# A change to a kernel

A Trainium2 kernel in raw Bass. Each change is traced through the code before it is run; then its result is given, and at the end why.

## The inputs

From the reference program:

~~~python
D_MODEL = 1024
BATCH = 1
SEQ = 1024
DEPTH = 2
GRID_W = 64
CTX_LEN = 256
HEAD_DIM = 64
GROUP_HEADS = 4
GROUP_WIDTH = GROUP_HEADS * HEAD_DIM
N_MIXERS = 4
MIX_WIDTH = N_MIXERS * GROUP_WIDTH
KV_HEADS = 2
KV_GROUPS = GROUP_HEADS // KV_HEADS
KV_WIDTH = KV_HEADS * HEAD_DIM
GDN_CONV = 3
GDN_CHUNK = 64
HGRN_CHUNK = 16
Q_BLOCK = 128
WINDOW = 128
ROPE_THETA = 10000.0
D_FF = 2816
FFN_CONV = 3
N_MOD = 6
EPS = 1e-6
NEG = -1e30
F32 = jnp.float32
IN_SIZES = (
    3 * GROUP_WIDTH,
    GROUP_WIDTH,
    2 * GROUP_HEADS,
    2 * GROUP_HEADS,
    GROUP_WIDTH,
    2 * KV_WIDTH,
    GROUP_WIDTH,
    2 * KV_WIDTH,
    GROUP_WIDTH,
    2 * GROUP_WIDTH,
    GROUP_WIDTH,
    GROUP_WIDTH,
)
IN_WIDTH = sum(IN_SIZES)
kernel_name = 'hybrid_parallel_heads_dit_block'
_drawn_inputs = setup_inputs
def setup_inputs(seed: int = 0) -> dict:
    key = jax.random.key(seed)
    ks = jax.random.split(key, 25)
    def normal(k, shape, scale):
        return jax.random.normal(k, shape, F32) * scale
    def gain(k, shape):
        return 1.0 + 0.05 * jax.random.normal(k, shape, F32)
    dt = jnp.exp(jax.random.uniform(ks[14], (DEPTH, 2, GROUP_HEADS), F32, math.log(1e-3), math.log(1e-1)))
    return {
        'x': normal(ks[0], (BATCH, SEQ, D_MODEL), 1.0),
        'c': normal(ks[1], (BATCH, D_MODEL), 1.0),
        'ctx': normal(ks[2], (BATCH, CTX_LEN, D_MODEL), 1.0),
        'c_ctx': normal(ks[3], (D_MODEL,), 1.0),
        'ada_w': normal(ks[4], (DEPTH, D_MODEL, N_MOD * D_MODEL), D_MODEL ** -0.5),
        'ada_b': normal(ks[5], (DEPTH, N_MOD * D_MODEL), 0.02),
        'norm_pre_mix': gain(ks[6], (DEPTH, D_MODEL)),
        'norm_post_mix': gain(ks[7], (DEPTH, D_MODEL)),
        'norm_pre_ffn': gain(ks[8], (DEPTH, D_MODEL)),
        'norm_post_ffn': gain(ks[9], (DEPTH, D_MODEL)),
        'w_in': normal(ks[10], (DEPTH, D_MODEL, IN_WIDTH), D_MODEL ** -0.5),
        'w_out': normal(ks[11], (DEPTH, MIX_WIDTH, D_MODEL), MIX_WIDTH ** -0.5),
        'gdn_conv_w': normal(ks[12], (DEPTH, GDN_CONV, 3 * GROUP_WIDTH), GDN_CONV ** -0.5),
        'gdn_a_log': jnp.log(jax.random.uniform(ks[13], (DEPTH, 2, GROUP_HEADS), F32, 1.0, 16.0)),
        'gdn_dt_bias': dt + jnp.log(-jnp.expm1(-dt)),
        'gdn_norm': gain(ks[15], (DEPTH, HEAD_DIM)),
        'attn_q_norm': gain(ks[16], (DEPTH, HEAD_DIM)),
        'attn_k_norm': gain(ks[17], (DEPTH, HEAD_DIM)),
        'swa_sink': normal(ks[18], (DEPTH, GROUP_HEADS), 0.5),
        'hgrn_lb_raw': normal(ks[19], (DEPTH, 2, GROUP_WIDTH), 0.5),
        'hgrn_norm': gain(ks[20], (DEPTH, HEAD_DIM)),
        'ffn_w_up': normal(ks[21], (DEPTH, D_MODEL, 2 * D_FF), D_MODEL ** -0.5),
        'ffn_conv_w': normal(ks[22], (DEPTH, FFN_CONV, 2 * D_FF), FFN_CONV ** -0.5),
        'ffn_conv_b': normal(ks[23], (DEPTH, 2 * D_FF), 0.02),
        'ffn_w_down': normal(ks[24], (DEPTH, D_FF, D_MODEL), D_FF ** -0.5),
    }
def setup_inputs(seed=0):
    import zlib
    import numpy as np
    out = dict(_drawn_inputs(seed))
    spreads = {}
    factors = {'gdn_norm': 2.953,
     'attn_q_norm': 8.0,
     'attn_k_norm': 8.0,
     'swa_sink': 59.076,
     'hgrn_lb_raw': 7.213,
     'hgrn_norm': 2.904,
     'ffn_conv_b': 4.096}
    for name, (base, spread) in spreads.items():
        noise = np.random.default_rng([zlib.crc32(name.encode()), seed]).standard_normal(out[name].shape)
        drawn = base * np.exp(spread * noise) if base else spread * noise
        out[name] = jnp.asarray(drawn.astype(out[name].dtype))
    for name, factor in factors.items():
        out[name] = (out[name] * factor).astype(out[name].dtype)
    return out
~~~

## The kernel

This version passes the check below. Parts that the changes do not touch are left out, as marked.

~~~python
from contextlib import ExitStack
import numpy as np
import concourse.bass as bass
from concourse import mybir
ALU = mybir.AluOpType
ACT = mybir.ActivationFunctionType
F32 = mybir.dt.float32
F32R = mybir.dt.float32r
U32 = mybir.dt.uint32
BF16 = mybir.dt.bfloat16
AX_X = mybir.AxisListType.X
P = 128
# ... lines 13 to 19 left out
KD = D_MODEL // P
# ... lines 21 to 143 left out
        self.sem, self.base = sem, 0
    def at(self, n):
        return self.base + n
# ... lines 147 to 195 left out
def modulation_blocks(dve, k, w, block, n, own):
    for q in range(n):
        for s in range(2):
            ins = dve.tensor_tensor_reduce(k.scratch[:, :], w[:, q, :], k.cact[:, s, :], 1.0, 0.0, ALU.mult, ALU.add,
# ... lines 200 to 203 left out
    dve.tensor_tensor(k.all_mods[:, bass.ds(block, n), :], k.dots[:, 0:n, :],
                      widen(k.ada_b[:, bass.ds(block, n)], 2), ALU.add).then_inc(own, 1)
    dve.wait_ge(own, 1)
    dve.sem_inc(own, -1)
def combine_gain(dve, k, layer, m, own):
    part = k.all_mods[:, (layer * N_MOD + m) * KD:(layer * N_MOD + m + 1) * KD, :]
    col = {1: V_PRE_MIX, 4: V_PRE_FFN, 2: V_POST_MIX, 5: V_POST_FFN}[m]
    if m in (1, 4):
        dve.tensor_scalar(part, part, 1.0, None, ALU.add).then_inc(own, 1)
# ... lines 213 to 226 left out
class Norm:
    def __init__(self, k, st, n, m_shift, m_scale, sq, acc, r, ps, spill=None, ada=None):
# ... lines 229 to 232 left out
        self.scaled, self.hi_dve, self.hi_pool = (k.sem(st, s) for s in ("scaled", "round_dve", "round_pool"))
# ... lines 234 to 254 left out
    def scalar(self, act, between):
# ... lines 256 to 280 left out
        for t in range(KD):
            act.wait_ge(self.scaled, 1)
            act.sem_inc(self.scaled, -1)
# ... lines 284 to 295 left out
    def vector(self, dve, between):
        k, n, acc, r, own = self.k, self.n, self.acc, self.r, self.own_v
        if self.ada is not None:
            for t in range(KD):
# ... lines 300 to 303 left out
                else:
                    ins = dve.tensor_tensor(acc[:, 0:n], acc[:, 0:n], self.sq[:, t % 2, 0:n], ALU.add)
# ... lines 306 to 319 left out
        if self.ada is not None:
# ... lines 321 to 323 left out
            dve.tensor_tensor(k.all_mods[:, 0:N_FIRST, :], self.ada_turned[:, 0:2 * N_FIRST].rearrange("p (n s) -> p n s", s=2),
                              widen(k.ada_b[:, 0:N_FIRST], 2), ALU.add).then_inc(own, 1)
# ... lines 326 to 333 left out
        def scale(t):
            dve.tensor_tensor(k.h[:, t, 0:n], k.xT[:, t, 0:n], self.ps[:, 0:n], ALU.mult).then_inc(self.scaled, 1)
# ... lines 336 to 394 left out
def input_projection_phase(k, a, layer):
    with k.phase() as st:
# ... lines 397 to 453 left out
        def taps(dve, s, tile, n):
# ... lines 455 to 457 left out
            for lo, hi in conv_parts(n):
                dve.scalar_tensor_tensor(out[:, s, lo + 1:hi], x[:, lo:hi - 1], k.vec(V_GCONV + j), out[:, s, lo + 1:hi],
                                         ALU.mult, ALU.add).then_inc(tap_done.sem, 1)
            for e, (lo, hi) in enumerate(conv_parts(n)):
                dve.wait_ge(tap_done.sem, tap_done.at(first + e + 1))
                dve.scalar_tensor_tensor(out[:, s, lo:hi - 1], x[:, lo + 1:hi], k.vec(V_GCONV + 12 + j), out[:, s, lo:hi - 1],
                                         ALU.mult, ALU.add).then_inc(side_done.sem, 1)
# ... lines 465 to 653 left out
def gdn_rows_phase(k, qkv, bg):
    with k.phase() as st:
# ... lines 656 to 667 left out
        with k.nc.Block() as block:
# ... lines 669 to 699 left out
            def _(dve):
# ... lines 701 to 718 left out
                dve.tensor_tensor(lin[g, :], lin[g, :], soft[g, :], ALU.add).then_inc(decay_sum.sem, 1)
# ... lines 720 to 746 left out
def gdn_mixer_phase(k, qkv, bg_rows, out, with_ctx):
    with k.phase() as st:
# ... lines 749 to 759 left out
        last = [bg_rows[:, 2 * P * d:2 * P * (d + 1)].rearrange("q (r a f) -> q r a f", r=2, a=2) for d in range(2)]
# ... lines 761 to 769 left out
        after = k.sb(st, "after", [P, 2, NT, H])
# ... lines 771 to 846 left out
        with k.nc.Block() as block:
# ... lines 848 to 1249 left out
            def _(dve):
# ... lines 1251 to 1287 left out
                def first_level(f, d):
# ... lines 1289 to 1292 left out
                    dve.tensor_tensor(Ti[d][f % 2][:, :, :],
                                      DT[:, 2 * P * d:2 * P * (d + 1)].rearrange("q (h f) -> q h f", h=H),
                                      by_head(eye), ALU.add).then_inc(ti_done[d].sem, 1)
# ... lines 1296 to 1303 left out
                def product_level(i, l, d):
# ... lines 1305 to 1308 left out
                    dve.tensor_tensor(T_, split_a(bank_pair(L[d], 2 * P, P)), T_, ALU.add).then_inc(ti_done[d].sem, 1)
                def new_values(b, s, d):
# ... lines 1311 to 1315 left out
                    dve.tensor_tensor(vn[d][half[r], :, :, :].rearrange("q p a f -> q p (a f)"),
                                      bank_pair(KK, 2 * P + P * d, P)[half[r], :, :],
                                      u[d][half[r], :, :, :].rearrange("q p a f -> q p (a f)"), ALU.add)\
                        .then_inc(vn_done[d].sem, 1)
                def new_state(b, s):
# ... lines 1321 to 1323 left out
                    for d in both:
# ... lines 1325 to 1327 left out
                        for a in both:
                            at = 512 * r + HD * a
                            ins = dve.scalar_tensor_tensor(state[:, d, a, :], state[:, d, a, :],
                                                           ecum[b % 2][:, d, a, end:end + 1], KK[:, at:at + HD],
                                                           ALU.mult, ALU.add)
                        ins.then_inc(state_done[d].sem, 1)
                def outputs(b):
# ... lines 1335 to 1339 left out
                    for d in both:
                        c = block_of(d, b)
                        place = out[:, :, c * P:(c + 1) * P]
                        dve.tensor_tensor(place, O[:, 2 * P * d:2 * P * (d + 1)].rearrange("q (a t) -> q a t", a=2), place,
                                          ALU.add).then_inc(o_added.sem, 1)
# ... lines 1345 to 1503 left out
def hgrn_mixer_phase(k, o, with_ctx):
    with k.phase() as st:
# ... lines 1506 to 1555 left out
        def adds(a, g):
            return [("add", a, d, g) for d in both]
        events = ([("diag", 0, e) for e in range(len(widths))] + lv(0, 0) + lv(0, 1) + lv(0, 2)
                  + [("diag", 1, e) for e in range(len(widths))] + lv(0, 3) + lv(0, 4) + lv(0, 5) + lv(1, 0)
                  + lv(1, 1) + adds(0, 0) + lv(1, 2) + adds(0, 1) + lv(1, 3) + [("out", 0, 0)] + lv(1, 4) + [("out", 0, 1)]
                  + lv(1, 5) + adds(1, 0) + [("add", 1, 0, 1)] + [("out", 1, g) for g in both])
# ... lines 1562 to 1564 left out
        def addition(a, d, g, r, i):
# ... lines 1566 to 1568 left out
            return place_of("add", a, d, g)[:, at:at + HD]
# ... lines 1570 to 1575 left out
        def wait_read(eng, *event):
# ... lines 1577 to 1583 left out
            elif kind == "add":
# ... lines 1585 to 1605 left out
        with k.nc.Block() as block:
# ... lines 1607 to 1678 left out
            def _(dve):
                def rows(a):
                    for d in both:
# ... lines 1682 to 1685 left out
                        dve.tensor_scalar(f[:, u, :], f[:, u, :], one_less, k.lb[:, u:u + 1], ALU.mult, ALU.add)\
                            .then_inc(rows_done.sem, 1)
                def start(a):
# ... lines 1689 to 1695 left out
                    dve.tensor_tensor(o[:, a, 0:n], kk[:, a, 0, 0:n], kk[:, a, 1, 0:n], ALU.add).then_inc(diag_in.sem, 1)
# ... lines 1697 to 1730 left out
                def scan(a, g):
                    dve.wait_ge(tots_done.sem, tots_done.at(6 * a + 6))
                    for j in range(10 * g, 10 * g + 10 - g):
                        for d in both:
# ... lines 1735 to 1740 left out
                            dve.scalar_tensor_tensor(states[a][:, d, j + 1, :], states[a][:, d, j, :],
                                                     tots[a][d][PAIRS - 1][:, chunk:chunk + 1],
                                                     addition(a, d, g, r, i), ALU.mult, ALU.add)\
                                .then_inc(state_done[d].sem, 1)
                def output(a, g):
# ... lines 1746 to 1750 left out
                    dve.tensor_tensor(place, place, src, ALU.add).then_inc(out_added.sem, 1)
# ... lines 1752 to 1759 left out
                for l in range(PAIRS - 1):
                    ins = dve.tensor_tensor(facing[:, l, :], k.const(C_PAIR + l * HD, HD),
                                            k.const(C_PAIR + (PAIRS + l) * HD, HD), ALU.add)
# ... lines 1763 to 1828 left out
            def _(pe):
# ... lines 1830 to 1871 left out
                def additions(a, d, g):
                    if (a, d, g) != (1, 1, 1):
                        take_place("add", a, d, g)
# ... lines 1875 to 1973 left out
class RowsAhead:
    def __init__(self, k, tiles, x, swapped, v):
        self.k, self.tiles, self.x, self.swapped, self.v = k, tiles, x, swapped, v
    def load(self, eng):
        k = self.k
        for j in range(3):
            rows = k.rows[self.tiles[j]]
# ... lines 1981 to 1983 left out
    def load_values(self, eng):
        eng.dma_start(self.v, self.k.rows[self.tiles[3]]).then_inc(self.k.v_ahead.sem, 16)
# ... lines 1986 to 1991 left out
def attention_rows_phase(k, rows, normed, extra, QA, QB, KA, KB, VO):
    with k.phase() as st:
# ... lines 1994 to 2008 left out
        with k.nc.Block() as block:
# ... lines 2010 to 2061 left out
            def _(dve):
# ... lines 2063 to 2078 left out
                def together(j):
                    dve.wait_ge(sin_done.sem, sin_done.at(j + 1))
                    dve.wait_ge(cos_done.sem, cos_done.at(j + 1))
                    dve.tensor_tensor(x[j][:, 0:SEQ], x[j][:, 0:SEQ], swapped[j][:, 0:SEQ], ALU.add).then_inc(added.sem, 1)
# ... lines 2083 to 2204 left out
def attention_phase(k, QA, QB, KA, KB, VO, oT_tile, window, with_ctx, ahead=None):
    with k.phase() as st:
# ... lines 2207 to 2241 left out
        with k.nc.Block() as block:
# ... lines 2243 to 2362 left out
            def _(dve):
# ... lines 2364 to 2389 left out
                def output(n):
                    b = blocks[n]
                    dve.wait_ge(pv_done.sem, pv_done.at(first_unit[n + 1]))
                    if window:
                        dve.wait_ge(sink_done.sem, sink_done.at(n + 1))
                        dve.tensor_tensor(share[:, n % 2, :], outs[n % 2][HD:P, 0:512], sinks[HD:P, n % 3, :],
                                          ALU.add).then_inc(den_done.sem, 1)
# ... lines 2397 to 2438 left out
def attention_groups(k, a, with_ctx):
    with k.phase() as st:
        QA, QB = (k.sb(st, n, [P, H, T], F32R) for n in ("QA", "QB"))
        KA, KB = (k.sb(st, n, [P, 2, T], F32R) for n in ("KA", "KB"))
        VO = k.sb(st, "VO", [P, 2, NT, P])
        assert k.nc.sbuf_base == k.table_at
        k.sb(st, "trig_place", [P, NC - N_MIX])
        extra = k.sb(st, "extra", [P, 3, T])
        full = full_rows(k, extra[:, 0, :])
        window = RowsAhead(k, (T_CK, T_CQ, T_CQ + 1, T_CV), [k.oT[:, t, :] for t in (0, 1, 4)],
                           [k.oT[:, 5, :], extra[:, 0, :], extra[:, 1, :]], extra[:, 2, :])
        attention_rows_phase(k, full, True, extra, QA, QB, KA, KB, VO)
        attention_phase(k, QA, QB, KA, KB, VO, 2, False, with_ctx, window)
        attention_rows_phase(k, window, False, extra, QA, QB, KA, KB, VO)
        attention_phase(k, QA, QB, KA, KB, VO, 4, True, with_ctx, DeltaQueriesAhead(k))
        k.table_ahead.base += 16
class Refresh:
    def __init__(self, k, segs, orders, m_gate, m_shift, m_scale, y, sq1, sq2, acc1, acc2, r1, r2, sums):
        self.k, self.segs, self.orders = k, segs, orders
        self.m_gate, self.m_shift, self.m_scale = m_gate, m_shift, m_scale
        self.y, self.sq1, self.sq2, self.acc1, self.acc2, self.r1, self.r2, self.sums = (
            y, sq1, sq2, acc1, acc2, r1, r2, sums)
        for m in self.names:
            k.mark(m)
    names = ("sq1_done acc1_done sum1_done ln1_done r1_done scaled x_added sq2_done acc2_done sum2_done ln2_done r2_done "
             "h_done hi_done lo_done").split()
    def mark(self, name):
        return self.k.mark(name)
    def mod(self, m, s, t):
        c = 1 if self.segs[s][0] >= SEQ else 0
        return self.k.mods[:, m * KD + t, c:c + 1]
    def cols(self, s):
        lo, w = self.segs[s]
        return slice(lo, lo + w)
    def square1(self, act, s, p, src):
        w = self.segs[s][1]
        sq1_done, acc1_done, sum1_done = (self.mark(m) for m in "sq1_done acc1_done sum1_done".split())
        if p == 0:
            if s >= 2:
                act.wait_ge(sum1_done.sem, sum1_done.at(s - 1))
            into = self.acc1[:, s % 2, 0:w]
        else:
            if s or p >= 3:
                act.wait_ge(acc1_done.sem, acc1_done.at(7 * s + max(p - 2, 0)))
            into = self.sq1[:, p % 2, 0:w]
        act.activation(into, src, ACT.Square).then_inc(sq1_done.sem, 1)
    def add1(self, dve, s, p):
        w = self.segs[s][1]
        sq1_done, acc1_done = self.mark("sq1_done"), self.mark("acc1_done")
        dve.wait_ge(sq1_done.sem, sq1_done.at(8 * s + p + 1))
        if p:
            acc = self.acc1[:, s % 2, 0:w]
            if p > 1:
                dve.wait_ge(acc1_done.sem, acc1_done.at(7 * s + p - 1))
            dve.tensor_tensor(acc, acc, self.sq1[:, p % 2, 0:w], ALU.add).then_inc(acc1_done.sem, 1)
    def sum1(self, pe, s):
        w = self.segs[s][1]
        acc1_done, sum1_done, ln1_done = self.mark("acc1_done"), self.mark("sum1_done"), self.mark("ln1_done")
        pe.wait_ge(acc1_done.sem, acc1_done.at(7 * s + 7))
        if s:
            pe.wait_ge(ln1_done.sem, ln1_done.at(s))
        pe.matmul(self.sums[0][:, 0:w], self.k.const(C_ONES), self.acc1[:, s % 2, 0:w], start=True, stop=True)\
            .then_inc(sum1_done.sem, 1)
    def ln1(self, act, s):
        w = self.segs[s][1]
        sum1_done, ln1_done, scaled = (self.mark(m) for m in "sum1_done ln1_done scaled".split())
        act.wait_ge(sum1_done.sem, sum1_done.at(s + 1))
        if s:
            act.wait_ge(scaled.sem, scaled.at(8 * s))
        act.activation(self.r1[:, 0:w], self.sums[0][:, 0:w], ACT.Ln, scale=1.0 / D_MODEL, bias=self.k.eps[:, 0:1])\
            .then_inc(ln1_done.sem, 1)
    def exp1(self, act, s):
        w = self.segs[s][1]
        ln1_done, r1_done = self.mark("ln1_done"), self.mark("r1_done")
        act.wait_ge(ln1_done.sem, ln1_done.at(s + 1))
        act.activation(self.r1[:, 0:w], self.r1[:, 0:w], ACT.Exp, scale=-0.5).then_inc(r1_done.sem, 1)
    def scale_y(self, dve, s, p):
        w, t = self.segs[s][1], self.orders[s][p]
        r1_done, scaled = self.mark("r1_done"), self.mark("scaled")
        dve.wait_ge(r1_done.sem, r1_done.at(s + 1))
# ... lines 2519 to 2530 stand in the diff
        act.wait_ge(x_added.sem, x_added.at(8 * s + p + 1))
        if p == 0:
            if s:
                act.wait_ge(sum2_done.sem, sum2_done.at(s))
            into = self.acc2[:, 0:w]
        else:
            if s or p >= 3:
                act.wait_ge(acc2_done.sem, acc2_done.at(7 * s + max(p - 2, 0)))
            into = self.sq2[:, p % 2, 0:w]
        act.activation(into, self.k.xT[:, t, self.cols(s)], ACT.Square).then_inc(sq2_done.sem, 1)
    def add2(self, dve, s, p):
        w = self.segs[s][1]
        sq2_done, acc2_done = self.mark("sq2_done"), self.mark("acc2_done")
        dve.wait_ge(sq2_done.sem, sq2_done.at(8 * s + p + 1))
        if p:
            if p > 1:
                dve.wait_ge(acc2_done.sem, acc2_done.at(7 * s + p - 1))
            dve.tensor_tensor(self.acc2[:, 0:w], self.acc2[:, 0:w], self.sq2[:, p % 2, 0:w], ALU.add)\
                .then_inc(acc2_done.sem, 1)
    def sum2(self, pe, s):
        w = self.segs[s][1]
        acc2_done, sum2_done, ln2_done = self.mark("acc2_done"), self.mark("sum2_done"), self.mark("ln2_done")
        pe.wait_ge(acc2_done.sem, acc2_done.at(7 * s + 7))
        if s:
            pe.wait_ge(ln2_done.sem, ln2_done.at(s))
        pe.matmul(self.sums[1][:, 0:w], self.k.const(C_ONES), self.acc2[:, 0:w], start=True, stop=True)\
            .then_inc(sum2_done.sem, 1)
    def factor2_of(self, s):
        w = self.segs[s][1]
        if self.segs[1][1] == 512:
            return self.acc1[:, 0, 256:256 + w] if s == 2 else self.r2[:, 0:w]
        at = 256 * (s % 2)
        return self.r2[:, at:at + w]
    def ln2(self, act, s):
        w = self.segs[s][1]
        sum2_done, ln2_done, h_done = (self.mark(m) for m in "sum2_done ln2_done h_done".split())
        act.wait_ge(sum2_done.sem, sum2_done.at(s + 1))
        if s:
            act.wait_ge(h_done.sem, h_done.at(8 * max(s - 1, 1)))
        act.activation(self.factor2_of(s), self.sums[1][:, 0:w], ACT.Ln, scale=1.0 / D_MODEL, bias=self.k.eps[:, 0:1])\
            .then_inc(ln2_done.sem, 1)
    def exp2(self, act, s):
        ln2_done, r2_done = self.mark("ln2_done"), self.mark("r2_done")
        act.wait_ge(ln2_done.sem, ln2_done.at(s + 1))
        act.activation(self.factor2_of(s), self.factor2_of(s), ACT.Exp, scale=-0.5).then_inc(r2_done.sem, 1)
    def factors(self, act, s):
        if s >= 1:
            self.ln1(act, s - 1)
        if s >= 2:
            self.ln2(act, s - 2)
        if s >= 1:
            self.exp1(act, s - 1)
        if s >= 2:
            self.exp2(act, s - 2)
    def scale_x(self, dve, s, t):
        r2_done, h_done = self.mark("r2_done"), self.mark("h_done")
        dve.wait_ge(r2_done.sem, r2_done.at(s + 1))
        dve.scalar_tensor_tensor(self.k.h[:, t, self.cols(s)], self.k.xT[:, t, self.cols(s)],
                                 self.mod(self.m_scale, s, t), self.factor2_of(s), ALU.mult, ALU.mult)\
            .then_inc(h_done.sem, 1)
    def upper(self, act, s, t):
        h_done, hi_done = self.mark("h_done"), self.mark("hi_done")
        act.wait_ge(h_done.sem, h_done.at(8 * s + t + 1))
        if s == 0 and self.segs[1][1] == 512 and t >= KD // 2:
            x_added = self.mark("x_added")
            act.wait_ge(x_added.sem, x_added.at(8 + KD // 2))
        act.activation(self.k.hi[:, t, self.cols(s)], self.k.h[:, t, self.cols(s)], ACT.Identity,
                       bias=self.mod(self.m_shift, s, t)).then_inc(hi_done.sem, 1)
    def lower(self, dve, s, t):
        hi_done, lo_done = self.mark("hi_done"), self.mark("lo_done")
        dve.wait_ge(hi_done.sem, hi_done.at(8 * s + t + 1))
        dve.scalar_tensor_tensor(self.k.lo[:, t, self.cols(s)], self.k.h[:, t, self.cols(s)],
                                 self.mod(self.m_shift, s, t), self.k.hi[:, t, self.cols(s)].bitcast(F32),
                                 ALU.add, ALU.subtract).then_inc(lo_done.sem, 1)
    def close(self):
        n = len(self.segs)
        for name in self.names:
            per = {"acc1_done": 7, "acc2_done": 7, "sum1_done": 1, "ln1_done": 1, "r1_done": 1, "sum2_done": 1,
                   "ln2_done": 1, "r2_done": 1}.get(name, 8)
            self.k.mark(name).base += per * n
# ... lines 2611 to 2618 left out
def mix_out_ffn_phase(k, a, layer, n):
    with k.phase() as st:
# ... lines 2621 to 2624 left out
        last = len(segs) - 1
        tiles = range(KD)
        orders = [list(tiles) if s % 2 == 0 else list(reversed(tiles)) for s in range(last + 1)]
# ... lines 2628 to 2663 left out
        instances = [(s, p, orders[s][p]) for s in range(last + 1) for p in tiles]
# ... lines 2665 to 2678 left out
        ref = Refresh(k, segs, orders, 2, 3, 4, mixed,
                      sq1, sq2, acc1, acc2, r1, r2, sums)
        sq1_done, x_added, lo_done = k.mark("sq1_done"), k.mark("x_added"), k.mark("lo_done")
# ... lines 2682 to 2714 left out
        def close_layer(sp):
            for t in tiles:
                sp.dma_start(k.h[:, t, 0:n], k.x_dram[:, t, 0:n]).then_inc(x_back.sem, 16)
            if layer == DEPTH - 1:
                for t in tiles:
# ... lines 2720 to 2735 left out
        def tensor_first_up(pe):
            pe.wait_ge(evicted.sem, evicted.at(end))
            for g, (lo, w) in enumerate(segs):
                if g == last - 1:
                    ref.sum2(pe, last)
# ... lines 2741 to 2838 left out
        def vector_up(dve):
            for u in range(FG):
                for s in range(2):
                    dve.wait_ge(centre_dve[s], 1)
                    dve.sem_inc(centre_dve[s], -1)
                    for lo, hi in parts:
                        dve.scalar_tensor_tensor(y[:, s, lo + 1:hi], ps[s][:, lo:hi - 1],
                                                 k.taps[:, s, 0:1], y[:, s, lo + 1:hi],
                                                 ALU.mult, ALU.add).then_inc(own["dve"], 1)
                        dve.wait_ge(own["dve"], 1)
                        dve.sem_inc(own["dve"], -1)
                        dve.scalar_tensor_tensor(y[:, s, lo:hi - 1], ps[s][:, lo + 1:hi],
                                                 k.taps[:, s, 2:3], y[:, s, lo:hi - 1],
                                                 ALU.mult, ALU.add).then_inc(own["dve"], 1)
# ... lines 2853 to 2856 left out
        def vector_down(dve, first=False, last_group=False):
            def add(o, src, lo, hi):
                if first:
                    ins = dve.tensor_copy(f[:, o, lo:hi], src)
                else:
                    ins = dve.tensor_tensor(f[:, o, lo:hi], src, f[:, o, lo:hi], ALU.add)
# ... lines 2863 to 2867 left out
            for o in range(KD):
                s = o % 2
                if o == 1:
                    dve.wait_ge(spare_dve, 1)
                    dve.sem_inc(spare_dve, -1)
                    add(o, spare[:, :], 0, SEQ)
                    dve.sem_inc(spare_free, 1)
                    if n > SEQ:
                        add(o, ps[1][:, SEQ:n], SEQ, n)
# ... lines 2877 to 2885 left out
                add(o, ps[s][:, 0:n], 0, n)
# ... lines 2887 to 2891 left out
        def add_square(dve, o):
# ... lines 2893 to 2897 left out
            dve.tensor_tensor(facc, facc, y[:, o % 2, 0:n], ALU.add).then_inc(facc_done.sem, 1)
        by_pool = (0, 2, 3, 5, 6)
        def close_rows(dve):
            dve.wait_ge(froot_done.sem, froot_done.at(1))
            dve.wait_ge(x_back.sem, x_back.at(16 * KD))
            for t in tiles:
# ... lines 2904 to 2908 left out
        def close_tile(dve, t):
# ... lines 2910 to 2912 left out
            dve.tensor_tensor(f[:, t, 0:n], k.h[:, t, 0:n], f[:, t, 0:n], ALU.add).then_inc(x_closed.sem, 1)
        def close_by_pool(pool):
            pool.wait_ge(x_back.sem, x_back.at(16 * KD))
            for t in by_pool:
                pool.wait_ge(fscaled.sem, fscaled.at(t + 1))
                pool.tensor_tensor(f[:, t, 0:n], k.h[:, t, 0:n], f[:, t, 0:n], ALU.add).then_inc(x_closed_pool.sem, 1)
# ... lines 2919 to 2966 left out
        with k.nc.Block() as block:
            @block.sync
            def _(sp):
                def spill(s):
                    sp.wait_ge(x_added.sem, x_added.at(8 * s + 8))
# ... lines 2972 to 2995 left out
            def _(pe):
                for i, (s, p, t) in enumerate(instances):
# ... lines 2998 to 3010 left out
                    if s >= 2 and p == 0:
                        ref.sum2(pe, s - 2)
                    if s and p == 0:
                        ref.sum1(pe, s - 1)
                ref.sum2(pe, last - 1)
                ref.sum1(pe, last)
# ... lines 3017 to 3027 left out
                if layer < DEPTH - 1:
                    pe.wait_ge(f_done.sem, f_done.at(KD))
                    for t in tiles:
# ... lines 3031 to 3036 left out
            def _(act):
                def round_o(s, t):
                    act.activation(k.hi[:, t, cols(s)], k.oT[:, t, cols(s)], ACT.Copy).then_inc(o_hi_done.sem, 1)
                def evict(i):
                    s, p, t = instances[i]
                    act.wait_ge(out_done.sem, out_done.at(i + 1))
                    if s >= 2:
                        act.wait_ge(x_added.sem, x_added.at(8 * s - 8))
                    act.activation(mixed(s, t), place_of(i), ACT.Copy).then_inc(evicted.sem, 1)
                    ref.square1(act, s, p, place_of(i))
                for t in tiles:
# ... lines 3048 to 3053 left out
                for i, (s, p, t) in enumerate(instances):
                    evict(i)
                    if p == 1:
                        ref.factors(act, s)
                    if 2 <= p <= 5:
                        for u in (2 * p - 4, 2 * p - 3):
                            if s >= 1:
                                ref.square2(act, s - 1, u)
                            if s >= 2:
                                ref.upper(act, s - 2, u)
                    if s < last:
                        round_o(s + 1, p)
                ref.factors(act, last + 1)
                for u in tiles:
                    ref.square2(act, last, u)
                ref.upper(act, last - 1, 0)
                ref.ln2(act, last)
                ref.exp2(act, last)
                for u in tiles[1:]:
                    ref.upper(act, last - 1, u)
                for u in tiles:
                    ref.upper(act, last, u)
                scalar_group(act, 0, 0, first=True)
                with act.Fori(0, N_FG // 2 - 1) as i:
                    for b in range(2):
                        scalar_group(act, i * 2 + (1 + b), 1 - b)
                scalar_group(act, N_FG - 2, 1)
                scalar_group(act, N_FG - 1, 0, last=True)
                round_down(act, last_hi, last_raw)
                for o in tiles:
                    act.wait_ge(f_done.sem, f_done.at(o + 1))
                    if o > 2:
                        act.wait_ge(facc_done.sem, facc_done.at(o - 2))
                    act.activation(y[:, o % 2, 0:n] if o else facc, f[:, o, 0:n], ACT.Square).then_inc(fsq_done.sem, 1)
                    act.wait_ge(fsq_done.sem, fsq_done.at(o + 1))
                    for lo, hi, c in token_parts(n):
                        ins = act.activation(f[:, o, lo:hi], f[:, o, lo:hi], ACT.Identity, scale=k.mods[:, 5 * KD + o, c:c + 1])
                    ins.then_inc(fmod_done.sem, 1)
                act.preload_act_table_set("natural_log_exp_and_others")
                act.wait_ge(fsum_done.sem, fsum_done.at(1))
                act.activation(froot, ps[0][:, 0:n], ACT.Ln, scale=1.0 / D_MODEL, bias=k.eps[:, 0:1]).then_inc(fln_done.sem, 1)
                act.wait_ge(fln_done.sem, fln_done.at(1))
                act.activation(froot, froot, ACT.Exp, scale=-0.5).then_inc(froot_done.sem, 1)
                if layer < DEPTH - 1:
                    for t in tiles:
                        wait_closed(act, t)
                        if t > 1:
                            act.wait_ge(xpart_done.sem, xpart_done.at(t - 1))
                        act.activation(y[:, t % 2, 0:n], f[:, t, 0:n], ACT.Square).then_inc(xsq_done.sem, 1)
                    act.wait_ge(xpart_done.sem, xpart_done.at(KD))
                    act.activation(factor[:, 0:n], ps[1][:, 0:n], ACT.Ln, scale=1.0 / D_MODEL, bias=k.eps[:, 0:1])\
                        .then_inc(xln_done.sem, 1)
                    act.wait_ge(xln_done.sem, xln_done.at(1))
                    act.activation(factor[:, 0:n], factor[:, 0:n], ACT.Exp, scale=-0.5).then_inc(xroot_done.sem, 1)
                    act.wait_ge(xroot_done.sem, xroot_done.at(1))
            @block.vector
            def _(dve):
                def rest_o(s, t):
                    dve.wait_ge(o_hi_done.sem, o_hi_done.at(8 * s + t + 1))
                    dve.tensor_tensor(k.o_lo[:, t, cols(s)], k.oT[:, t, cols(s)], k.hi[:, t, cols(s)].bitcast(F32),
                                      ALU.subtract).then_inc(o_lo_done.sem, 1)
                def rest_w(j):
                    q = loads[j][0] % 4
                    dve.wait_ge(w_hi_done.sem, w_hi_done.at(j + 1))
                    dve.tensor_tensor(w_lo[q], w_raw[q] if j else k.out_first[:, :, :], w_hi[q].bitcast(F32), ALU.subtract)\
                        .then_inc(w_lo_done.sem, 1)
                for s in range(2):
                    dve.sem_inc(ps_free[s], 1)
                    dve.sem_inc(wd_free[s], 1)
                for t in tiles:
                    rest_o(0, t)
                    if t == 0:
                        rest_w(0)
                rest_w(1)
                rest_w(2)
                for i, (s, p, t) in enumerate(instances):
                    ref.add1(dve, s, p)
                    if fresh.get(i + 3, early) < early:
                        rest_w(fresh[i + 3])
                    if s and p == 2:
                        dve.wait_ge(evicted.sem, evicted.at(8 * s))
                        dve.wait_ge(out_done.sem, out_done.at(8 * s))
                    if 2 <= p <= 5:
                        group = (2 * p - 4, 2 * p - 3)
# ... lines 3138 to 3145 stand in the diff
                    if s >= 1 and 2 <= p <= 6:
                        for u in range(max(2 * p - 5, 0), min(2 * p - 3, KD)):
                            ref.add2(dve, s - 1, u)
                    if s >= 2 and 2 <= p <= 6:
                        for u in range(max(2 * p - 5, 0), min(2 * p - 3, KD)):
                            ref.lower(dve, s - 2, u)
                dve.wait_ge(evicted.sem, evicted.at(end))
                dve.wait_ge(out_done.sem, out_done.at(end))
# ... lines 3154 to 3161 stand in the diff
                    ref.scale_x(dve, last - 1, u)
                    if u > 1:
                        ref.lower(dve, last - 1, u - 2)
                for u in range(KD - 2, KD):
                    ref.lower(dve, last - 1, u)
                for u in tiles:
                    ref.scale_x(dve, last, u)
                    if u > 1:
                        ref.lower(dve, last, u - 2)
                for u in range(KD - 2, KD):
                    ref.lower(dve, last, u)
                dve.sem_inc(spare_free, 1)
                vector_up(dve)
                vector_up(dve)
                dve.wait_ge(spilled.sem, spilled.at(16 * (last + 1)))
                vector_down(dve, first=True)
                vector_up(dve)
                vector_down(dve)
                with dve.Fori(0, N_FG // 2 - 1) as i:
                    for b in range(2):
                        vector_up(dve)
                        vector_down(dve)
                vector_down(dve, last_group=True)
                close_rows(dve)
                dve.wait_ge(spare_free, 1)
                dve.sem_inc(spare_free, -1)
                for s in range(2):
                    dve.wait_ge(ps_free[s], 1)
                    dve.sem_inc(ps_free[s], -1)
                    dve.wait_ge(wd_free[s], 1)
                    dve.sem_inc(wd_free[s], -1)
            @block.gpsimd
            def _(pool):
                for s in range(2):
                    pool.sem_inc(y_free[s], 1)
                def weights(j):
                    q = loads[j][0] % 4
                    if j == 0:
                        pool.wait_ge(k.out_ahead.sem, k.out_ahead.at(16))
                        pool.tensor_copy(w_hi[q], k.out_first[:, :, :]).then_inc(w_hi_done.sem, 1)
                        return
                    if j == 4:
                        pool.wait_ge(w_hi_done.sem, w_hi_done.at(4))
                    pool.wait_ge(w_in[q].sem, w_in[q].at(16 * nth_in(j)))
                    pool.tensor_copy(w_hi[q], w_raw[q]).then_inc(w_hi_done.sem, 1)
                def first_up(s):
                    pool.wait_ge(wu_in[s], 16)
                    pool.sem_inc(wu_in[s], -16)
                    pool.tensor_copy(wu_hi[:, s], wu_raw[:, s]).then_inc(own["pool"], 1)
                    pool.wait_ge(own["pool"], 1)
                    pool.sem_inc(own["pool"], -1)
                    pool.tensor_tensor(wu_lo[:, s], wu_raw[:, s], wu_hi[:, s].bitcast(F32), ALU.subtract)\
                        .then_inc(own["pool"], 1)
                    pool.wait_ge(own["pool"], 1)
                    pool.sem_inc(own["pool"], -1)
                    pool.sem_inc(wu_pe[s], 1)
                def rest_w(j):
                    q = loads[j][0] % 4
                    pool.wait_ge(w_hi_done.sem, w_hi_done.at(j + 1))
                    pool.tensor_tensor(w_lo[q], w_raw[q], w_hi[q].bitcast(F32), ALU.subtract).then_inc(w_lo_pool.sem, 1)
                def rest_o(s, t):
                    pool.wait_ge(o_hi_done.sem, o_hi_done.at(8 * s + t + 1))
                    pool.tensor_tensor(k.o_lo[:, t, cols(s)], k.oT[:, t, cols(s)], k.hi[:, t, cols(s)].bitcast(F32),
                                       ALU.subtract).then_inc(o_lo_pool.sem, 1)
                weights(0)
                for i, (s, p, t) in enumerate(instances):
                    j = fresh.get(i + 3, 0)
                    if j >= early:
                        weights(j)
                        rest_w(j)
                    if j == 7:
# ... lines 3233 to 3239 stand in the diff
                        pool_group(pool, 1 - b)
                pool_group(pool, 1)
                pool_group(pool, 0, last=True)
                rest_down(pool, last_hi, last_raw, last_lo)
                close_by_pool(pool)
                for s in range(2):
                    pool.wait_ge(y_free[s], 1)
                    pool.sem_inc(y_free[s], -1)
        ref.close()
        for q in range(4):
            w_in[q].base += 16 * len([t for t, _ in loads[1:] if t % 4 == q])
        k.out_ahead.base += 16
        for m in (x_back, stored):
            m.base += 16 * KD if m is x_back or layer == DEPTH - 1 else 0
        for m, count in ((x_closed, KD - len(by_pool)), (x_closed_pool, len(by_pool)), (fmod_done, KD), (f_done, KD), (fsq_done, KD), (facc_done, KD - 1), (fsum_done, 1), (fln_done, 1),
                         (froot_done, 1), (fscaled, KD)):
            m.base += count
        if layer < DEPTH - 1:
            for m, count in ((xsq_done, KD), (xpart_done, KD), (xln_done, 1), (xroot_done, 1)):
                m.base += count
        for m, count in ((w_hi_done, len(loads)), (w_lo_done, early), (w_lo_pool, len(loads) - early),
                         (o_hi_done, end), (o_lo_done, KD), (o_lo_pool, end - KD),
                         (out_done, end), (evicted, end), (spilled, 16 * (last + 1))):
            m.base += count
def build(nc, a):
    k = Chip(nc)
    with ExitStack() as st:
        k.whole = st
        k.rows = nc.dram_tensor("rows", (N_IN, P, T), F32).ap()
        k.x_dram = nc.dram_tensor("x_spilled", (P, KD, T), F32).ap()
        k.consts = k.sb(st, "consts", [P, N_BASE])
        k.all_vecs = k.sb(st, "vecs", [P, DEPTH, NV])
        k.ada_b = k.sb(st, "ada_b", [P, N_BLOCKS])
        k.all_mods = k.sb(st, "mods", [P, N_BLOCKS, 2])
        k.eps = k.sb(st, "eps", [P, 1])
        k.dots = k.sb(st, "dots", [P, 2, 2])
        k.cond = k.sb(st, "cond_cols", [P, KD, 2])
        k.out_ahead = Mark(k.sem(st, "out_ahead"))
        k.delta_ahead = [Mark(k.sem(st, f"delta_ahead{j}")) for j in range(2)]
        k.x_ahead, k.swapped_ahead = ([Mark(k.sem(st, f"{m}{j}")) for j in range(3)] for m in ("x_ahead", "swapped_ahead"))
        k.v_ahead, k.table_ahead = Mark(k.sem(st, "v_ahead")), Mark(k.sem(st, "table_ahead"))
        k.x_tiles = [Mark(k.sem(st, f"x_tile{t}")) for t in range(KD)]
        k.all_lb = k.sb(st, "lb", [P, DEPTH, 8])
        k.all_expa = k.sb(st, "expa", [P, DEPTH, 1])
        k.all_sink = k.sb(st, "sink", [P, DEPTH, H])
        k.taps = k.sb(st, "taps", [P, 2, 4])
        k.xT = k.sb(st, "xT", [P, KD, T])
        load_phase(k, a)
        for layer in range(DEPTH):
            with_ctx = layer < DEPTH - 1
            n = T if with_ctx else SEQ
            k.vecs, k.lb, k.expa, k.sink = (t[:, layer, :] for t in (k.all_vecs, k.all_lb, k.all_expa, k.all_sink))
            k.mods = k.all_mods[:, layer * N_MOD * KD:(layer + 1) * N_MOD * KD, :]
            with ExitStack() as trunk:
                k.count += 1
                k.oT, k.o_lo = k.h, k.lo = k.twin(trunk, "h_whole", [P, KD, T])
                if layer == 0:
                    k.table_at = k.nc.sbuf_base + 4 * T * (2 * H + 6)
                    k.table = k.nc.alloc_sbuf_tensor_at("trig", [P, NC - N_MIX], F32, offset=k.table_at)
                with ExitStack() as mixers:
                    k.mix = k.sb(mixers, "mix", [P, max(N_MIX - N_BASE, 2 * D_MODEL)], side="right")
                    with ExitStack() as inner:
                        k.hi = k.sb(inner, "h_hi", [P, KD, T], F32R)
                        input_projection_phase(k, a, layer)
                    hgrn_group(k, with_ctx, lambda sp: load_attention_ahead(k, a, sp))
                    attention_groups(k, a, with_ctx)
                    gdn_group(k, a, layer, with_ctx)
                with ExitStack() as inner:
                    k.count += 1
                    k.hi = k.sb(inner, "h_hi", [P, KD, T], F32R)
                    mix_out_ffn_phase(k, a, layer, n)
def layouts(x, c, ctx, c_ctx, ada_w, ada_b, norm_pre_mix, norm_post_mix, norm_pre_ffn, norm_post_ffn,
            w_in, w_out, gdn_conv_w, gdn_a_log, gdn_dt_bias, gdn_norm, attn_q_norm, attn_k_norm,
            swa_sink, hgrn_lb_raw, hgrn_norm, ffn_w_up, ffn_conv_w, ffn_conv_b, ffn_w_down):
    def cols(v):
        return np.asarray(v).reshape(-1, P).T
    def tiles(w, n_k):
        return np.asarray(w).reshape(n_k, P, -1, P).transpose(2, 1, 0, 3)
    out = {"xT": np.concatenate([np.asarray(x)[0], np.asarray(ctx)[0]]).T.reshape(KD, P, T).transpose(1, 0, 2)}
    out["cond"] = np.tile(np.stack([np.asarray(c)[0], np.asarray(c_ctx)]), (P, 1, 1))
# ... lines 3320 to 3330 left out
    for l in range(DEPTH):
        w = w_in[l]
        qkv_z, beta, a, rest = w[:, :1024], w[:, 1024:1032], w[:, 1032:1040], w[:, 1040:].copy()
        for at in (0, 512):
            q = rest[:, at:at + 256].reshape(-1, H, HD)[:, heads]
            rest[:, at:at + 256] = q.reshape(-1, 256)
        last = np.zeros((D_MODEL, P), w.dtype)
        last[:, BETA_ROW:BETA_ROW + 8] = beta
        last[:, G_ROW:G_ROW + 8] = a
        ins.append(tiles(np.concatenate([qkv_z, rest, last], 1), KD)[list(TILE_ORDER)])
# ... lines 3341 to 3358 left out
    out["w_out"] = np.stack([tiles(w, KD) for w in np.asarray(w_out)])
    out["w_up"] = np.stack([tiles(w, KD) for w in np.asarray(ffn_w_up)])
# ... lines 3361 to 3375 left out
~~~

## The check

Each version is built for the chip and then run in the instruction-level simulator with its race detector on. The run must end, and the outputs must be finite and agree with the reference within bounds. A version can fail by a data race, a semaphore race, a deadlock, NaN or inf, wrong values, a read of memory that it has not written, or a refusal by the build. The simulator fills memory that was never written with NaN and refuses most reads of bytes that still belong to an earlier tile.

## Change 1, to the kernel above

~~~diff
--- before.py
+++ after.py
@@ -2519,12 +2519,12 @@
         y = self.y(s, t)
         dve.scalar_tensor_tensor(y, y, self.mod(self.m_gate, s, t), self.r1[:, 0:w], ALU.mult, ALU.mult)\
             .then_inc(scaled.sem, 1)
-    def add_x(self, dve, s, p):
+    def add_x(self, pool, s, p):
         t = self.orders[s][p]
         scaled, x_added = self.mark("scaled"), self.mark("x_added")
         x = self.k.xT[:, t, self.cols(s)]
-        dve.wait_ge(scaled.sem, scaled.at(8 * s + p + 1))
-        dve.tensor_tensor(x, x, self.y(s, t), ALU.add).then_inc(x_added.sem, 1)
+        pool.wait_ge(scaled.sem, scaled.at(8 * s + p + 1))
+        pool.tensor_tensor(x, x, self.y(s, t), ALU.add).then_inc(x_added.sem, 1)
     def square2(self, act, s, p):
         w, t = self.segs[s][1], self.orders[s][p]
         x_added, sq2_done, acc2_done, sum2_done = (self.mark(m) for m in "x_added sq2_done acc2_done sum2_done".split())
@@ -3138,8 +3138,6 @@
                         if s >= 1:
                             for u in group:
                                 ref.scale_y(dve, s - 1, u)
-                            for u in group:
-                                ref.add_x(dve, s - 1, u)
                         if s >= 2:
                             for u in group:
                                 ref.scale_x(dve, s - 2, u)
@@ -3154,8 +3152,6 @@
                 for u in range(KD + 2):
                     if u < KD:
                         ref.scale_y(dve, last, u)
-                    if 1 <= u <= KD:
-                        ref.add_x(dve, last, u - 1)
                     if u >= 2:
                         ref.add2(dve, last, u - 2)
                 for u in tiles:
@@ -3233,7 +3229,12 @@
                         first_up(0)
                     if s < last:
                         rest_o(s + 1, p)
+                    if s and 2 <= p <= 5:
+                        for u in (2 * p - 4, 2 * p - 3):
+                            ref.add_x(pool, s - 1, u)
                 first_up(1)
+                for u in tiles:
+                    ref.add_x(pool, last, u)
                 pool_group(pool, 0, first=True)
                 with pool.Fori(0, N_FG // 2 - 1) as i:
                     for b in range(2):
~~~

### Trace

1. The diff, hunk by hunk.
 - Hunk 1: `add_x(self, dve, s, p)` becomes `add_x(self, pool, s, p)`. The wait on `scaled`, the add of `self.y(s, t)` into `k.xT` and the increment of `x_added` now run on GpSimd.
 - Hunk 2: in the vector loop, the two `add_x(dve, s - 1, u)` calls for trips 2..5 go away.
 - Hunk 3: in the vector tail, `add_x(dve, last, u - 1)` goes away.
 - Hunk 4: in the GpSimd loop, `add_x(pool, s - 1, u)` is added for `u in (2 * p - 4, 2 * p - 3)`, placed after `rest_o(s + 1, p)`. After `first_up(1)`, eight calls of `add_x(pool, last, u)` are added.

2. Operand legality. The add reads and writes `self.k.xT[:, t, cols]`, which is SBUF (`k.xT = k.sb(...)`), and reads `self.y(s, t)`, which is `mixed`. `evict` copies PSUM into `mixed(s, t)` and `square1` squares the PSUM place itself. The allocation of `mixed` is in left-out lines. The Trainium skill's PSUM page forbids GpSimd any PSUM operand. Nothing printed puts `mixed` in PSUM, and the copy out of `place_of(i)` suggests SBUF. No fault is shown here.

3. Removed waits. The old vector `add_x` carried one wait, `scaled.at(8 * s + p + 1)`, and its add made xT current for later vector reads. Does the vector engine still see the sums? `scale_x` reads xT behind `r2_done.at(s + 1)`. That follows `exp2`, `ln2`, `sum2_done`, seven `acc2_done`, the eight `sq2_done` of the segment, and each `square2` waits for `x_added.at(8 * s + p + 1)`. So all eight GpSimd adds of a segment complete before its `scale_x`. This read stays ordered through the chain, with no direct wait needed.

4. Reuse of `mixed`. `evict` for s >= 2 waits for `x_added.at(8 * s - 8)`, which counts segments 0..s-2 in full. The count comes from the same mark, with one producer engine still, so the numbers keep their meaning. `spill(s)` waits for `x_added.at(8 * s + 8)` likewise. Both waits rest on increments attached to the adds, so the values are sound wherever the add runs.

5. How many segments has layer 0? `n = T` there, with 1024 tokens plus 256 of context, so 1280 columns. Each segment is the width of one matmul output into `self.sums[0][:, 0:w]`, and a matmul output fits at most 512 fp32 columns. So at least three segments exist and `last >= 2`. `factor2_of` agrees: with `segs[1][1] == 512` it treats `s == 2` as a case of its own. Hence `s = 1` satisfies `s < last` in layer 0.

6. First trips, s = 0. On GpSimd, `weights`, `rest_w`, then `rest_o(1, p)` for p = 0..7; `if s and ...` keeps `add_x` out. `rest_o(1, p)` waits for `o_hi_done.at(8 + p + 1)`, values 9..16. ScalarE at s = 0 runs `evict(i)`, then at p in 2..5 neither `square2` nor `upper` (both need s >= 1), then `round_o(1, p)`. No new dependency is met, so segment 0 runs as before.

7. s = 1, p = 0 and 1. GpSimd runs `rest_o(2, 0)` and `rest_o(2, 1)`, waiting for `o_hi_done` 17 and 18. ScalarE issues `round_o(2, 0)` at the end of trip (1, 0), and at (1, 1) runs `factors(act, 1)`, which is `ln1(0)` and `exp1(0)`, then `round_o(2, 1)`. `ln1(0)` needs `sum1_done` 1, which PE issues at (1, 0) from vector adds of segment 0; none of this touches `x_added`. These trips complete.

8. s = 1, p = 2, question: does each of ScalarE and GpSimd need the other to go first?
 ScalarE's order in this trip is `evict(i)`, then `ref.square2(act, s - 1, u)` for u = 0 and 1, then `if s < last: round_o(s + 1, p)`, that is `round_o(2, 2)`.
 `square2(act, 0, 0)` begins with `act.wait_ge(x_added.sem, x_added.at(8 * s + p + 1))`, so `x_added` must reach 1.
 GpSimd's order is `rest_o(2, 2)` first, with `pool.wait_ge(o_hi_done.sem, o_hi_done.at(8 * s + t + 1))`: 16 + 2 + 1 = 19. Only after it comes `ref.add_x(pool, 0, 0)`, the first increment of `x_added`.

9. Can `o_hi_done` reach 19 otherwise? The mark advances per layer by `(o_hi_done, end)`, one for each instance. The loop gives 8 per s < last through `round_o(s + 1, p)`, so 8 * last, and the remaining 8 are segment 0, rounded before the loop (lines 3048 to 3053, not printed, fit that count). So 8 + 8 + 2 = 18 exist when ScalarE enters trip (1, 2), and the nineteenth is `round_o(2, 2)`, which stands behind `square2(act, 0, 0)`.

10. Can `x_added` reach 1 otherwise? Both vector call sites are deleted by hunks 2 and 3. The only remaining calls are the two GpSimd ones, and the first in program order is `add_x(pool, 0, 0)` in trip (1, 2), behind `rest_o(2, 2)`. A wait on an in-order instruction stream stops what follows it: the skill describes each engine as having its own instruction stream and synchronising only through semaphores, and ScalarE and GpSimd queues as strict FIFO. So ScalarE holds at `x_added >= 1`, GpSimd at `o_hi_done >= 19`, and neither can pass.

11. Did the earlier arrangement avoid this? There the vector engine performed `add_x(dve, 0, 0)` after `scale_y(dve, 0, ...)`, and the printed vector loop has no wait on segment 2's `o_hi_done` (`rest_o(0, t)` only). So the circle closes only through the new placement after `rest_o`.

12. Remaining places, briefly. The tail loop `add_x(pool, last, u)` follows `first_up(1)`, whose `wu_in` load is issued from sync lines that are left out; its order against the last spill is not visible. It is never reached. The vector tail's `add2(dve, last, u - 2)` waits for `sq2_done`, and ScalarE's `square2(act, last, u)` for `x_added`, with no circle of its own seen.

13. Weighing. The circular wait in layer 0 at trip (1, 2) does not depend on timing, comes before any output, and involves no bad memory access beforehand. The forecast is that the run stops with ScalarE and GpSimd waiting on each other, a deadlock.

Verdict before the run: it deadlocks (chance of passing: 3 in 100).

### Result

The version deadlocked.

~~~text
DeadlockException: Deadlock detected!
simulate(): machine quiescent with 23 timeline(s) still parked — deadlock:
  core 0 I-12879: parked on SemWait { wait: SyncWait { sync_type: semaphore, id: 182, ant_name: Some("mark19_5"), wait_mode: sem_ge_imm, wait_value: Some(26), wait_reg: None }, receive_overhead_ns: 0 }
  core 0 I-13449: parked on SemWait { wait: SyncWait { sync_type: semaphore, id: 174, ant_name: Some("mark11_3"), wait_mode: sem_ge_imm, wait_value: Some(45), wait_reg: None }, receive_overhead_ns: 12 }
  core 0 I-15311: parked on SemWait { wait: SyncWait { sync_type: semaphore, id: 182, ant_name: Some("mark19_5"), wait_mode: sem_ge_imm, wait_value: Some(19), wait_reg: None }, receive_overhead_ns: 8 }
  core 0 I-16256: parked on SemWait { wait: SyncWait { sync_type: semaphore, id: 183, ant_name: Some("mark20_5"), wait_mode: sem_ge_imm, wait_value: Some(33), wait_reg: None }, receive_overhead_ns: 11 }
  core 0 I-17217: parked on SemWait { wait: SyncWait { sync_type: semaphore, id: 169, ant_name: Some("mark6_3"), wait_mode: sem_ge_imm, wait_value: Some(82), wait_reg: None }, receive_overhead_ns: 35 }
[cut]
~~~

## Trying a fix

Steps 8 to 10 found it: `mark6_3` at 82 fits GpSimd's `rest_o(2, 2)`; `mark19_5` at 19 and 26, seven apart, fits `x_added` in `square2` and `spill(0)`. Adds must precede `rest_o`; the tail adds likewise precede `first_up(1)`. The message is cut.

~~~diff
--- before.py
+++ after.py
@@ -3228,12 +3228,12 @@
                     if j == 7:
                         first_up(0)
-                    if s < last:
-                        rest_o(s + 1, p)
                     if s and 2 <= p <= 5:
                         for u in (2 * p - 4, 2 * p - 3):
                             ref.add_x(pool, s - 1, u)
-                first_up(1)
+                    if s < last:
+                        rest_o(s + 1, p)
                 for u in tiles:
                     ref.add_x(pool, last, u)
+                first_up(1)
                 pool_group(pool, 0, first=True)
                 with pool.Fori(0, N_FG // 2 - 1) as i:
~~~

The adds now wait only for `scaled`, which VectorE raises after `square1` of the same trip; ScalarE issues that before `square2`, so the circle opens. No count changes. The remaining risk is in left-out sync lines: a `spill` placed before a load would hold GpSimd before the adds that the spill counts, if `weights(j)` waits for that load ahead of those adds. Such a placement seems unlikely, so a pass is expected. Chance of passing: 80 in 100.

The patched version passed the check.

The patched version passed in the simulator and was not run on a chip. The move above `rest_o(s + 1, p)` cures the fault. "The tail adds likewise precede `first_up(1)`" is not a shown need: `first_up(1)` waits on `wu_in[1]`, whose load is left out, so this second move is a guess, and no run tested it alone. It gives up casting `wu_hi[:, 1]` ahead of the last adds. The adds stay on GpSimd.

## Why change 1 failed

The rule comes from the code's wait order and the Trainium skill's overview: each engine has its own instruction stream, and the streams synchronise only through semaphores. A wait holds whatever stands behind it, so an increment must not stand behind a wait that needs it. Before the change the adds stood in the vector engine's stream, behind no wait for a later segment's `o_hi_done`. A chip would hang too (not run).

The trace in hindsight. The forecast of a deadlock was right, and steps 8 to 10, which decided it, hold. Step 2 rested on the left-out allocation of `mixed`; the patched version has the same GpSimd operands, so the build accepts them. Step 9 inferred segment 0's eight increments from left-out lines, and no run settles that count by itself. Step 12 left open the order of the tail adds behind `first_up(1)`. The failing run never reached the tail, and the patched version has the two the other way round.

To carry over. When work with a semaphore increment moves to another engine's loop, list the waits and increments of the engines involved in program order, and check that the moved increment does not stand behind a wait whose producer is itself, directly or through other engines, behind a wait on that increment.
